# A change to a kernel

A Trainium2 kernel in raw Bass. Each change is traced through the code before it is run; then its result is given, and at the end why.

## The inputs

From the reference program:

~~~python
D_MODEL = 1024
BATCH = 1
SEQ = 256
DEPTH = 1
HEAD_DIM = 64
N_HEADS = 4
BRANCH_W = N_HEADS * HEAD_DIM
N_BRANCH = 4
Q_BLOCK = 128
CMP_BLOCK = 32
SEL_BLOCK = 64
SEL_TOPK = 16
NSA_WINDOW = 512
SWA_WINDOW = 128
SWA_KV_HEADS = 2
RET_CHUNK = 128
RMS_EPS = 1e-6
LN_EPS = 1e-5
NEG_INF = -1e30
TINY = 1e-30
FORCED_SCORE = 1e4
IN_WIDTHS = (
    BRANCH_W, 6 * HEAD_DIM, 3 * N_HEADS, BRANCH_W,
    BRANCH_W, SWA_KV_HEADS * HEAD_DIM, SWA_KV_HEADS * HEAD_DIM, BRANCH_W,
    BRANCH_W, BRANCH_W, BRANCH_W, BRANCH_W,
    BRANCH_W, BRANCH_W, BRANCH_W, BRANCH_W,
)
IN_W = sum(IN_WIDTHS)
IN_OFFSETS = tuple(int(v) for v in np.cumsum(IN_WIDTHS)[:-1])
DEPTH_2 = 2
N_A_LAYERS = DEPTH_2 // 2
N_B_LAYERS = DEPTH_2 - N_A_LAYERS
CONV_WIDTH = 31
DIFF_HEADS = 8
DIFF_HEAD_DIM = 64
DIFF_V_DIM = 2 * DIFF_HEAD_DIM
ROT_DIM = DIFF_HEAD_DIM // 4
ROPE_THETA = 500000.0
MEM_TOKENS = 256
MEM_HEADS = 4
MEM_HEAD_DIM = D_MODEL // MEM_HEADS
SUBLN_EPS = 1e-5
def setup_inputs(seed=0):
    out = dict(first_inputs(seed))
    for name, value in second_inputs(seed + 1).items():
        if name != "x":
            out[name + "_2"] = value
    return out
def setup_inputs(seed=0):
    import zlib
    import numpy as np
    out = dict(_drawn_inputs(seed))
    spreads = {}
    factors = {'b_ada': 3.063,
     'norm_g': 3.098,
     'cmp_pos': 8.0,
     'sink': 8.0,
     'norm_mix_2': 3.468,
     'norm_mem_2': 8.0,
     'norm_ffn_2': 3.117,
     'norm_final_2': 2.963,
     'conv_b_pw1_2': 5.93,
     'conv_ln_g_2': 2.907,
     'conv_ln_b_2': 5.5,
     'conv_b_pw2_2': 3.209,
     'kv_norm_2': 4.857,
     'diff_lambda_k1_2': 4.685,
     'diff_lambda_k2_2': 5.248,
     'diff_subln_g_2': 6.195}
    for name, (base, spread) in spreads.items():
        noise = np.random.default_rng([zlib.crc32(name.encode()), seed]).standard_normal(out[name].shape)
        drawn = base * np.exp(spread * noise) if base else spread * noise
        out[name] = jnp.asarray(drawn.astype(out[name].dtype))
    for name, factor in factors.items():
        out[name] = (out[name] * factor).astype(out[name].dtype)
    return out
~~~

## The kernel

This version passes the check below. Parts that the changes do not touch are left out, as marked.

~~~python
from contextlib import ExitStack
import numpy as np
import concourse.bass as bass
from concourse import mybir
F32 = mybir.dt.float32
F32R = mybir.dt.float32r
I32 = mybir.dt.int32
ALU = mybir.AluOpType
ACT = mybir.ActivationFunctionType
AX = mybir.AxisListType
P = 128
D = 1024
S = 256
NT = S // P
KT = D // P
# ... lines 16 to 27 left out
CK, CN = 4, 512
# ... lines 29 to 42 left out
N_VECTOR_ROWS = sum(n for *_, n in VECTORS.values())
# ... lines 44 to 94 left out
def weight_plan(w):
# ... lines 96 to 125 left out
    values = [chunk for c in range(0, D, CN) for chunk in chunks(w["mem_w_v_2"][0], KT, [(c, CN)])]
    plan.extend(values[:2])
# ... lines 128 to 147 left out
    plan.extend(values[2:])
# ... lines 149 to 189 left out
class Ring:
    def __init__(self, name, tensors):
        self.name, self.tensors, self.at, self.keys = name, tensors, {}, []
    def take(self, key):
        if key not in self.at:
            self.at[key] = len(self.keys)
            self.keys.append(key)
# ... lines 197 to 201 left out
    def before(self, key):
        i = self.at.get(key, 0) - len(self.tensors)
        return self.free(self.keys[i]) if i >= 0 else None
class Operand:
    def __init__(self, name, parts, before=None):
        self.name, (self.high, self.low, *parts), self.before = name, parts, before
# ... lines 208 to 214 left out
class Kernel:
    N_RAW, N_SPLIT = 4, 3
# ... lines 217 to 240 left out
    def pair(self, name, tiles, n=S, at=None):
        step = 4 * tiles * n
        return tuple(self.sb(f"{name}_{part}", [P, tiles, n], F32R, None if at is None else at + i * step)[:, :, :]
                     for i, part in enumerate(("high", "low")))
# ... lines 245 to 280 left out
    def layout(self):
# ... lines 282 to 292 left out
        self.H_mem, self.H_ffn = ([ops[f"{name}{layer}"] for layer in range(2)] for name in ("mem", "ffn"))
# ... lines 294 to 330 left out
        self.norms = {
            ("mem", 0): Norm(self, "mem0", self.H_mem[0]), ("ffn", 0): Norm(self, "ffn0", self.H_ffn[0]), ("after", 0): Norm(self, "kv", self.H_kv),
            ("q", 1): Norm(self, "q", self.H_q, "kv"), ("mem", 1): Norm(self, "mem1", self.H_mem[1]), ("ffn", 1): Norm(self, "ffn1", self.H_ffn[1]),
# ... lines 334 to 404 left out
def weave(tasks, fill=(), limit=3, ahead=False):
# ... lines 406 to 418 left out
    drain(fill)
def interleave(lane, queues, fill, spread=False, ahead=False):
# ... lines 421 to 438 left out
    while more or any(tasks or active for tasks, _, active in queues):
# ... lines 440 to 444 left out
        else:
            drain(row)
# ... lines 447 to 450 left out
        drain(row)
def drain(gen):
    for _ in gen:
        pass
# ... lines 455 to 472 left out
def vec_split(k, n, gate=True):
    if n < len(k.split):
        i, j = k.split[n], n % k.N_SPLIT
        raw, (high, low) = raw_of(k, i), parts_of(k, i, j)
        k.vec.wait_ge(("weights high", i), ("weights", i), ("multiplied", n - k.N_SPLIT) if n >= k.N_SPLIT else None)
        k.vec.eng.tensor_tensor(low, raw, high.bitcast(F32), ALU.subtract).then_inc(*k.vec.tells("weights_low", ("weights low", i)))
        if gate and i + 1 < len(k.plan) and k.plan[i + 1][2][0] == "gate":
            vec_modulation(k, *k.plan[i + 1][2])
def vec_modulation(k, name, n, first):
# ... lines 482 to 484 left out
    for j in range(CK):
# ... lines 486 to 491 left out
        else:
            V.eng.scalar_tensor_tensor(total, raw[:, j, :], number, total, ALU.mult, ALU.add).then_inc(
                *V.tells("modulations", (name, n), ("weights low", i)))
# ... lines 495 to 505 left out
def pe_block(k, key, x, tiles, items, order=None, inside={}, early={}):
    pe = k.pe
    for b in range(1 + max(i[0] for i in items)):
        k.product.take((key, b))
    if order is None:
        order = [(first, items) for first in range(0, tiles, CK)]
    else:
        order = [(first, [i for i in items if i[0] in mine]) for first, mine in order]
    started = set()
    for step, (first, part) in enumerate(order):
        i = pe.chunk
        high, low = parts_of(k, k.split[i], i % k.N_SPLIT)
        pe.wait_ge(("weights low", k.split[i]), x.ready(first // CK))
        n = 0
        for b, off, t, col, w in part:
            bank = k.product.of((key, b))
            if b not in started:
                pe.wait_ge(k.product.before((key, b)))
            for j, kt in enumerate(range(first, min(first + CK, tiles))):
                for xs, ws in ((x.low, high), (x.high, low), (x.high, high)):
                    if t is None:
                        a, r, wide = ws[:, j, col:col + P], xs[:, kt, :], S
                    else:
                        a, r, wide = xs[:, kt, t * P:(t + 1) * P], ws[:, j, col:col + w], w
                    mm = pe.eng.matmul(bank[:, off:off + wide], a, r, start=b not in started, stop=True, skip_group_check=True)
                    started.add(b)
                    n += 1
                    if (step, n) in early:
                        mm.then_inc(*pe.tells("products", early[step, n]))
                    if (step, n) in inside:
                        inside[step, n]()
                if pe.between and (t is not None or j % 2):
                    next(pe.between, None)
        pe.chunk += 1
        mm.then_inc(*pe.tells("products", ("products", key, step), ("products", key), ("multiplied", i), x.taken(first // CK)))
        yield step
def tokens(w=CN):
    return [(t, 0, t, 0, w) for t in range(NT)]
FEATURES = [(i // 2, S * (i % 2), None, P * i, P) for i in range(CK)]
def pe_apart(k, key, ring, x):
# ... lines 546 to 548 left out
    for step, first in enumerate(range(0, KT, CK)):
        i = pe.chunk
        pe.chunk += 1
        high, low = parts_of(k, k.split[i], i % k.N_SPLIT)
        pe.wait_ge(("weights low", k.split[i]), x.ready(step))
        for b in range(CK):
# ... lines 555 to 557 left out
            for j in range(CK):
                pe.eng.matmul(bank[:, :].rearrange("p (i n) -> p i n", n=S), high[:, j, column], x.parts[:, :, first + j, :], start=first + j == 0,
                              stop=True, skip_group_check=True)
                mm = pe.eng.matmul(bank[:, 0:S], low[:, j, column], x.high[:, first + j, :], start=False, stop=True, skip_group_check=True)
# ... lines 562 to 566 left out
def pe_columns(k, key, x, tiles, inside={}, early={}):
    return pe_block(k, key, x, tiles, tokens(), None, inside, early)
def pe_square(k, key, x, inside={}):
    return pe_block(k, key, x, KT, [(2 * n + t, 0, t, 0, CN) for n in range(2) for t in range(NT)],
                    [(first, (2 * n, 2 * n + 1)) for first in range(0, KT, CK) for n in range(2)], inside)
# ... lines 572 to 577 left out
def turned_views(k, key, x, tile0, t, n=CK):
    at = slice(tile0, tile0 + n)
    hi, lo = (v[:, at, t * P:(t + 1) * P] for v in (x.high, x.low))
# ... lines 581 to 585 left out
def vec_turn(k, key, x, tile0, t, n=CK, scale=None):
    hi, lo, ps = turned_views(k, key, x, tile0, t, n)
    k.vec.wait_ge(x.free(tile0 // CK), ("turned", key), ("operand high", key))
    if scale is None:
        low = k.vec.eng.tensor_tensor(lo, ps, hi.bitcast(F32), ALU.subtract)
    else:
        low = k.vec.eng.scalar_tensor_tensor(lo, ps, scale, hi.bitcast(F32), ALU.mult, ALU.subtract)
    low.then_inc(*k.vec.tells("operand_low", x.ready(tile0 // CK), k.small.free(key)))
# ... lines 594 to 603 left out
        g.wait_ge(g.last)
        g.eng.tensor_scalar(root, root, scale, None, ALU.mult).then_inc(*g.tells("roots", ("root", key)))
class Norm:
    def __init__(self, k, name, x=None, of=None):
        self.k, self.name, self.x, self.of = k, name, x, of or name
    def views(self, n, t):
        at = slice(n * CN, (n + 1) * CN)
        return self.k.X[:, t, at], self.k.HN[:, t, at], self.k.gains[0][:, at]
    def act(self, n, t):
        x, A, k = self.views(n, t)[0], self.k.act, self.k
        sums = k.stat(("sums", self.name), 2 * NT)
        i = n * NT + t
        A.wait_ge(A.last, ("x", self.of, n, t))
        A.eng.activation(k.junk[:, :], x, ACT.Square, accum_out=sums[:, i:i + 1]).then_inc(*A.tells("squares", ("squares", self.name)))
    def pool_finish(self):
        g, k = self.k.pool, self.k
        sums, mean = k.stat(("sums", self.name), 2 * NT), k.stat(("mean", self.name), NT)
        g.wait_ge(g.last, ("squares", self.name))
        g.eng.tensor_tensor(mean, sums[:, 0:NT], sums[:, NT:2 * NT], ALU.add).then_inc(*g.tells("pool_steps"))
        g.wait_ge(g.last)
        g.eng.tensor_scalar(mean, mean, 1.0 / D, RMS_EPS, ALU.mult, ALU.add).then_inc(*g.tells("pool_steps"))
        g.wait_ge(g.last)
        g.eng.tensor_tensor(self.roots(), mean, k.half[:, 0:NT], ALU.pow).then_inc(*g.tells("roots", ("root", self.name)))
    def roots(self):
        return self.k.stat(("roots", self.name), NT)
    def root(self, t):
        return self.roots()[:, t:t + 1]
    def pe_turn(self, n, b):
        k, key = self.k, (self.name, n, b)
        bank = k.small.take(key)
        k.pe.wait_ge(("x", self.of, n, 0), ("x", self.of, n, 1), k.small.before(key))
        for j in range(2):
            c = (CK * n + 2 * b + j) * P
            for t in range(NT):
                tr = k.pe.eng.transpose(bank[:, j * S + t * P:j * S + (t + 1) * P], k.X[:, t, c:c + P], k.ident)
        tr.then_inc(*k.pe.tells("turned", ("turned", key)))
    def pe_behind(self, step, n, places):
        return {(step, at): lambda b=b: self.pe_turn(n, b) for b, at in enumerate(places)}
    def turned(self, n, b):
        for j in range(2):
            f = CK * n + 2 * b + j
            yield self.x.high[:, f, :], self.x.low[:, f, :], self.k.small.of((self.name, n, b))[:, j * S:(j + 1) * S], self.k.vcol[self.name][:, f:f + 1]
    def act_turn(self, n):
        A = self.k.act
        for b in range(2):
            key = (self.name, n, b)
            A.wait_ge(self.x.free(n), ("turned", key))
            for hi, _, ps, gain in self.turned(n, b):
                A.eng.activation(hi, ps, ACT.Copy, scale=gain).then_inc(*A.tells("operand_high", ("operand high", key)))
    def act_squares(self, n):
        for t in range(NT):
            self.act(n, t)
    def vec_turn(self, n):
        V = self.k.vec
        for b in range(2):
            key = (self.name, n, b)
            V.wait_ge(self.x.free(n), ("turned", key), ("operand high", key))
            for hi, lo, ps, gain in self.turned(n, b):
                V.eng.scalar_tensor_tensor(lo, ps, gain, hi.bitcast(F32), ALU.mult, ALU.subtract).then_inc(
                    *V.tells("operand_low", self.x.ready(n), self.k.small.free(key)))
WIDE_PLACES, NARROW_PLACES = (9, 13), (16, 24)
def pe_add_to_x(k, key, x, norm, inside={}):
    for _ in pe_square(k, key, x, {**inside, **norm.pe_behind(3, 0, WIDE_PLACES)}):
        yield
def act_split_memory(k, layer, what):
    of, high = (k.mem_keys, k.keys_high) if what == "keys" else (k.mem_values, k.values_high)
    k.act.wait_ge(k.act.last, (f"mem {what}", layer))
    k.act.eng.activation(high[:, :, :], of[:, :, :], ACT.Copy).then_inc(*k.act.tells("memory_high", (f"{what} high", layer)))
def vec_split_memory(k, layer, what):
    of, high, low = (k.mem_keys, k.keys_high, k.keys_low) if what == "keys" else (k.mem_values, k.values_high, k.values_low)
# ... lines 674 to 680 stand in the diff
        if layer is not None and step in SPLIT_MEMORY:
            act_split_memory(k, layer, SPLIT_MEMORY[step])
        if step == 3:
            norm.act_turn(0)
            norm.act_squares(0)
        yield
def vec_add_to_x(k, key, norm, layer=None):
    for step in range(4):
        if step == 3:
            for t in range(NT):
                vec_add(k, (key, t), ("products", key, 2), norm, 0, t)
        vec_chunk(k)
        if layer is not None and step in SPLIT_MEMORY:
            vec_split_memory(k, layer, SPLIT_MEMORY[step])
        if step == 3:
            norm.vec_turn(0)
            for t in range(NT):
                vec_add(k, (key, 2 + t), ("products", key, 3), norm, 1, t)
        yield
def vec_add(k, bank, done, norm, n, t, scale=None, *ready):
    V, x, ps = k.vec, k.X[:, t, n * CN:(n + 1) * CN], k.product.of(bank)[:, :]
    V.wait_ge(done, *ready)
    if scale is None:
        add = V.eng.tensor_tensor(x, x, ps, ALU.add)
    else:
        add = V.eng.scalar_tensor_tensor(x, ps, scale, x, ALU.mult, ALU.add)
    add.then_inc(*V.tells("x_sums", ("x", norm.name, n, t), k.product.free(bank)))
ROWS = {"norm_g": 0, "shift": KT, "scale": 2 * KT}
def pool_condition(k):
    w, g = k.w, k.pool
    for name, vector in (("norm_g", w["norm_g"][0]), ("shift", w["b_ada"][0, 0:D]), ("scale", w["b_ada"][0, D:2 * D])):
        g.eng.dma_start(k.cond_rows[ROWS[name]:ROWS[name] + KT, :], vector.rearrange("(k p) -> k p", p=P)).then_inc(*k.landed("load_rows", "condition rows"))
    g.eng.memset(k.gate[:, :], 0.0).then_inc(*g.tells("pool_steps"))
    g.wait_ge(g.last)
    g.eng.dma_start(k.gate[0:1, :], w["b_ada"][0:1, 2 * D:3 * D]).then_inc(*k.landed("load_gate_bias", "gate bias"))
    pool_inverse_root(k, "first", k.stat(("sums", "first"), NT), D, RMS_EPS, "first squares")
    at = 0
    for source, row, n in VECTORS.values():
        vector = w[source] if row is None else w[source][row]
        g.eng.dma_start(k.vector_rows[at:at + n, :], vector.rearrange("(k p) -> k p", p=P)).then_inc(*k.landed("load_vectors", "vectors"))
        at += n
    g.ended("condition")
    g.wait_ge(*k.all_ended("condition"))
def pe_first_columns(k, q):
    key, sums = ("columns", q), modulation_sums(k, "first", q)
    bank = k.small.take(key)
    k.pe.wait_ge(("first", q), "common rest" if q == QUARTERS - 1 else "common", k.small.before(key))
    for j in range(4):
        mm = k.pe.eng.matmul(bank[:, j:j + 1], sums[:, j * P:(j + 1) * P], k.ones[:, 0:1], start=j == 0, stop=True, skip_group_check=True)
    mm.then_inc(*k.pe.tells("columns", key))
def pe_scale_and_turn_x(k):
    bank = k.small.take(("x", 0))
    k.pe.wait_ge("first diagonal", k.small.before(("x", 0)))
    for j in range(2):
        for t in range(NT):
            at = j * S + t * P
            mm = k.pe.eng.matmul(bank[:, at:at + P], k.X[:, t, j * P:(j + 1) * P], k.first_diagonal[:, t, :], start=at == 0, stop=True, skip_group_check=True)
    mm.then_inc(*k.pe.tells("turned", ("x turned", 0)))
def pe_turn_x(k, q):
    bank = k.small.take(("x", q))
    k.pe.wait_ge("scaled x", k.small.before(("x", q)))
    for j in range(2):
        for t in range(NT):
            c = (2 * q + j) * P
            tr = k.pe.eng.transpose(bank[:, j * S + t * P:j * S + (t + 1) * P], k.scaled_x[:, t, c:c + P], k.ident)
    tr.then_inc(*k.pe.tells("turned", ("x turned", q)))
def pe_warm(k, n):
    k.pe.wait_ge("zeros")
    for _ in range(n):
        k.pe.eng.matmul(k.product.tensors[-1][:, 0:S], k.zeros[:, 0:P], k.zeros[:, P:P + S], start=True, stop=True, skip_group_check=True)
# ... lines 751 to 763 left out
def pe_first_block(k):
    pe, begun = k.pe, set()
    items = [("d_qk", *item) for item in FEATURES] + [("d_vz", b, 0, t, CN, CN) for b, _, t, _, _ in tokens()]
    for name, b, *_ in items:
        k.product.take((name, b))
    for q in range(QUARTERS):
# ... lines 770 to 773 left out
        for n, (name, b, off, t, col, w) in enumerate(items):
            if n == CK:
                pe.wait_ge(("weights", k.split[i], "values"))
# ... lines 777 to 836 left out
def vec_first_low(k, q):
    V, at, of = k.vec, slice(q % 2 * 2, q % 2 * 2 + 2), slice(2 * q, 2 * q + 2)
    V.wait_ge(("first high", q))
    V.eng.tensor_tensor(k.H_first.low[:, of, :], k.whole[:, at, :], k.H_first.high[:, of, :].bitcast(F32), ALU.subtract).then_inc(
# ... lines 841 to 880 left out
def act_values(k, key, vt, zt, *ready):
    A, w_v, w_z, branch = k.act, vt.shape[-1], zt.shape[-1], key[0]
    for t in range(NT):
        bank = k.product.of((key, t))
        A.wait_ge(("products", key, 1), *ready)
        A.eng.activation(vt[:, t, :], bank[:, 0:w_v], ACT.Copy).then_inc(*A.tells("values", branch + "_v"))
        A.eng.activation(zt[:, t, :], bank[:, w_v:w_v + w_z], ACT.Tanh, scale=0.5).then_inc(*A.tells("values", (branch + "_z", t)))
# ... lines 888 to 933 left out
def pe_mix_keys(k, key, slot, v, h, done, values, *events):
    bank, vh, mm = k.small.take(key), slice(h * HD, (h + 1) * HD), k.pe.eng.matmul
    k.pe.wait_ge(done, values, k.small.before(key))
# ... lines 937 to 956 left out
def turned_y_views(k, branch):
    x = k.y_op[branch]
    hi, lo = (v.rearrange("p k (t n) -> p t k n", t=NT) for v in (x.high, x.low))
# ... lines 960 to 1083 left out
    sp, sums, after = turned.of(key), k.small.take(("c sums", h)), table(k, "after")
# ... lines 1085 to 1133 left out
def pe_softmax(k, name, q, kk_of, v_of, heads, t, queries, values):
# ... lines 1135 to 1145 left out
    pe.wait_ge(("turned rows", key), values, k.small.before((key, "mixed")))
# ... lines 1147 to 1217 left out
def pe_compressed(k):
# ... lines 1219 to 1234 left out
    b0, b1 = k.small.take("cmp keys"), k.small.take("cmp values")
    pe.wait_ge("cmp hidden", "cmp hidden 4", "cmp_w2", k.small.before("cmp keys"), k.small.before("cmp values"))
    pe.eng.matmul(b0[0:HD, 0:NC], k.cmp_w2[0:HD, :], hid[0:HD, :], start=True, stop=True).then_inc(*pe.tells("compressed", "cmp keys"))
    pe.eng.matmul(b1[0:NH * NC, 0:HD], hid4[HD:P, :], k.cmp_w2[HD:P, :], start=True, stop=True).then_inc(*pe.tells("compressed", "cmp values"))
    yield
    bank = k.small.take("cmp scores")
    pe.wait_ge("cmp keys copied", k.small.before("cmp scores"))
# ... lines 1242 to 1256 left out
    pe.wait_ge("cmp turned copied", "cmp values copied", k.small.before("cmp mixed"))
# ... lines 1258 to 1278 left out
def vec_compressed(k, y):
# ... lines 1280 to 1298 left out
    V.wait_ge("cmp keys")
    V.eng.tensor_scalar(kc[0:HD, :], k.small.of("cmp keys")[0:HD, 0:NC], 0.5, None, ALU.mult).then_inc(
        *V.tells("cmp_kv", "cmp keys copied", k.small.free("cmp keys")))
    V.wait_ge("cmp values", "block")
    V.eng.scalar_tensor_tensor(vc.rearrange("p (h d) -> p h d", d=HD), k.small.of("cmp values")[0:half, 0:HD].unsqueeze(1).broadcast_to((half, NH, HD)),
                               0.5, table(k, "block")[0:half, :].rearrange("p (h d) -> p h d", d=HD), ALU.mult, ALU.mult).then_inc(
        *V.tells("cmp_kv", "cmp values copied", k.small.free("cmp values")))
# ... lines 1306 to 1404 left out
def pe_branches(k):
    told = dict.fromkeys("abcd", 0)
    def fill():
        yield from pe_first_block(k)
        yield from pe_block(k, "c_qk", k.H_first, KT, FEATURES)
        yield from pe_columns(k, "c_vz", k.H_first, KT)
        yield from pe_block(k, "b_qk", k.H_first, KT, FEATURES[:3])
        yield from pe_block(k, "b_vz", k.H_first, KT, tokens(384))
        yield from pe_block(k, "a_vz", k.H_first, KT, tokens(2 * HD + 3 * NH + BW))
        yield from pe_block(k, "a_qk", k.H_first, KT, FEATURES)
# ... lines 1415 to 1539 left out
def pe_first_output(k):
    for n in range(D // CN):
        drain(pe_merge_branch(k, ORDER[-1], n))
# ... lines 1543 to 1546 left out
    drain(pe_square(k, "w_out", k.H_merged))
# ... lines 1548 to 1569 left out
def vec_first_output(k):
    V = k.vec
    k.fills["vec"] = vec_chunks(k, 8)
    for n in range(D // CN):
        drain(vec_merge_branch(k, ORDER[-1], n))
    for n in range(2):
        next(k.fills["vec"])
        vec_turn_merged(k, n)
    squares, means, roots = k.stat("first_squares", 4 * NT), k.stat("first_means", 2 * NT), k.two_roots
    s4 = squares.rearrange("p (s n t) -> p s n t", s=2, n=2)
    m1, m2, inverse = means[:, 0:NT], means[:, NT:2 * NT], k.stat("first_inverse", NT)
    blocks = [(n, t, slice(n * CN, (n + 1) * CN)) for n in range(2) for t in range(NT)]
    def normed(n):
        for _, t, at in blocks[NT * n:NT * n + NT]:
            V.wait_ge(V.last, ("first gain", 1))
            V.eng.tensor_tensor(k.HN[:, t, at], k.X[:, t, at], k.gains[1][:, at], ALU.mult).then_inc(*V.tells("gained"))
    for _ in range(3):
        vec_chunk(k)
    for n, t, at in blocks:
        bank, x, hn = ("w_out", 2 * n + t), k.X[:, t, at], k.HN[:, t, at]
        V.wait_ge(("products", "w_out", n + 2), "layer gate")
        V.eng.tensor_tensor(hn, k.product.of(bank)[:, :], k.gate[:, at], ALU.mult).then_inc(*V.tells("vec_steps", k.product.free(bank)))
        V.wait_ge(V.last)
        V.eng.tensor_tensor(x, x, hn, ALU.add).then_inc(*V.tells("x_sums", ("first x", 0, n, t)))
        if (n, t) == (0, NT - 1):
            vec_chunk(k)
    for n, t, at in blocks:
        x = k.X[:, t, at]
        V.wait_ge(("first gain", 0), ("first squared", 0, n, t))
        V.eng.tensor_tensor(x, x, k.gains[0][:, at], ALU.mult).then_inc(*V.tells("x_sums", ("first x", 1, n, t)))
    V.wait_ge(("first squares", 0))
    V.eng.tensor_tensor(m1, s4[:, 0, 0, :], s4[:, 0, 1, :], ALU.add).then_inc(*V.tells("vec_steps"))
    V.wait_ge(V.last)
    V.eng.tensor_scalar(m1, m1, 1.0 / D, RMS_EPS, ALU.mult, ALU.add).then_inc(*V.tells("first_means", ("first mean", 0)))
    V.wait_ge(V.last)
    V.eng.reciprocal(inverse, m1).then_inc(*V.tells("vec_steps"))
    normed(0)
    V.wait_ge(("first squares", 1))
    V.eng.tensor_tensor(m2, s4[:, 1, 0, :], s4[:, 1, 1, :], ALU.add).then_inc(*V.tells("vec_steps"))
    V.wait_ge(V.last)
    V.eng.tensor_tensor(m2, m2, inverse, ALU.mult).then_inc(*V.tells("vec_steps"))
    V.wait_ge(V.last)
    V.eng.tensor_scalar(m2, m2, 1.0 / D, RMS_EPS, ALU.mult, ALU.add).then_inc(*V.tells("first_means", ("first mean", 1)))
    normed(1)
    V.wait_ge(("first root", 0), ("first root", 1))
    V.eng.tensor_tensor(roots[:, NT:2 * NT], roots[:, 0:NT], roots[:, NT:2 * NT], ALU.mult).then_inc(*V.tells("two_roots", "two roots"))
    V.ended("first")
    V.wait_ge(*k.all_ended("first"))
def pe_memory_keys(k, layer, inside=({}, {}), in_values=({}, {})):
    for n in range(D // CN):
        yield from pe_block(k, ("keys", layer, n), k.mem_op, KT, FEATURES, inside=inside[n])
    for n in range(D // CN):
        yield from pe_columns(k, ("values", layer, n), k.mem_op, KT, in_values[n])
def act_keys_out(k, layer, n):
    A, key = k.act, ("keys", layer, n)
    for b in range(2):
        A.wait_ge(A.last, ("products", key, 1))
        A.eng.activation(k.mem_keys[:, 4 * n + 2 * b:4 * n + 2 * b + 2, :], k.product.of((key, b))[:, :].rearrange("p (k n) -> p k n", n=S),
                         ACT.Copy).then_inc(*A.tells("memory_kv", ("mem keys", layer), k.product.free((key, b))))
def act_values_out(k, layer, n):
    A, key = k.act, ("values", layer, n)
    A.wait_ge(("products", key, 1))
    for t in range(NT):
        A.eng.activation(k.mem_values[:, t, n * CN:(n + 1) * CN], k.product.of((key, t))[:, :], ACT.Copy).then_inc(
            *A.tells("memory_kv", ("mem values", layer), k.product.free((key, t))))
def act_memory_keys(k, layer, inside={}):
    for out in (act_keys_out, act_values_out):
        for n in range(D // CN):
            for step in range(2):
                act_chunk(k)
                if out is act_keys_out and (n, step) in inside:
                    inside[n, step]()
                if step:
                    out(k, layer, n)
                yield
# ... lines 1645 to 1660 stand in the diff
        (1, 8): lambda: pe_memory_mix(k, layer, 2), (1, 14): lambda: pe_memory_mix(k, layer, 3)}))
    pe.ended(("memory", layer))
def pe_memory_scores(k, layer, h):
    key, pe = ("mem", layer, h), k.pe
    bank = k.small.take((key, "scores"))
    pe.wait_ge(("mem q", layer, h), ("keys split", layer), k.small.before((key, "scores")))
    for t in range(NT):
        for j in range(MHT):
            kt = h * MHT + j
            for n, (q, keys) in enumerate(((k.q_low, k.keys_high), (k.q_high, k.keys_low), (k.q_high, k.keys_high))):
                mm = pe.eng.matmul(bank[:, t * S:(t + 1) * S], q[:, kt, t * P:(t + 1) * P], keys[:, kt, :],
                                   start=t + j + n == 0, stop=True, skip_group_check=True)
    mm.then_inc(*pe.tells("scores", ("scores", key)))
def pe_memory_turn(k, layer, h):
    key, pe = ("mem", layer, h), k.pe
    bank, s = k.small.take((key, "turned")), k.rows.of(key)[:, :].rearrange("p (t n) -> p t n", t=NT)
    pe.wait_ge(("shares", key), k.small.before((key, "turned")))
    for i, (j, t) in enumerate((j, t) for j in range(2) for t in range(NT)):
        tr = pe.eng.transpose(bank[:, i * P:(i + 1) * P], s[:, t, j * P:(j + 1) * P], k.ident)
    tr.then_inc(*pe.tells("turned", ("turned", key), k.rows.free(key)))
def pe_memory_mix(k, layer, h):
    key, pe = ("mem", layer, h), k.pe
    bank, (high, low) = k.small.take((key, "mixed")), shares_parts(k, layer, h)
    pe.wait_ge(("shares split", key), ("values split", layer), k.small.before((key, "mixed")))
    for f in range(MHT):
        c = (h * MHT + f) * P
        for j in range(2):
            for n, (values, p) in enumerate(((k.values_low, high), (k.values_high, low), (k.values_high, high))):
                mm = pe.eng.matmul(bank[:, f * S:(f + 1) * S], values[:, j, c:c + P], p[:, j, :],
                                   start=f + j + n == 0, stop=True, skip_group_check=True)
    mm.then_inc(*pe.tells("mixed", ("mixed", key), k.turned.free(key)))
def memory_q_views(k, layer, h):
    at = slice(2 * h, 2 * h + 2)
    return k.q_high[:, at, :], k.q_low[:, at, :], k.product.of((("mem q", layer, h // 2), h % 2))[:, :].rearrange("p (k n) -> p k n", n=S)
def act_memory_q(k, layer, h):
    A, (high, _, ps) = k.act, memory_q_views(k, layer, h)
    A.wait_ge(("products", ("mem q", layer, h // 2), 1))
    A.eng.activation(high, ps, ACT.Copy).then_inc(*A.tells("memory_q", ("mem q high", layer, h)))
def vec_memory_q(k, layer, h):
    V, (high, low, ps) = k.vec, memory_q_views(k, layer, h)
    V.wait_ge(("mem q high", layer, h))
    V.eng.tensor_tensor(low, ps, high.bitcast(F32), ALU.subtract).then_inc(
        *V.tells("memory_q_low", ("mem q", layer, h), k.product.free((("mem q", layer, h // 2), h % 2))))
def shares_parts(k, layer, h):
    high = k.turned.of(("mem", layer, h))[:, :].bitcast(F32R).rearrange("p (j n) -> p j n", n=S)
    return high, k.H_mem[layer].low[:, CK + h % 2 * 2:CK + h % 2 * 2 + 2, :]
def act_memory_turned(k, layer, h):
    A, key = k.act, ("mem", layer, h)
    k.turned.take(key)
    A.wait_ge(A.last, ("turned", key), k.turned.before(key))
    A.eng.activation(shares_parts(k, layer, h)[0], k.small.of((key, "turned"))[:, :].rearrange("p (j n) -> p j n", n=S), ACT.Copy).then_inc(
        *A.tells("turned_rows", ("shares high", key)))
def vec_memory_turned(k, layer, h):
    V, key = k.vec, ("mem", layer, h)
    high, low = shares_parts(k, layer, h)
    V.wait_ge(("shares high", key), k.turned.before(key))
    V.eng.tensor_tensor(low, k.small.of((key, "turned"))[:, :].rearrange("p (j n) -> p j n", n=S), high.bitcast(F32), ALU.subtract).then_inc(
        *V.tells("turned_low", ("shares split", key), k.small.free((key, "turned"))))
def act_memory_exp(k, layer, h):
    A, key, scales = k.act, ("mem", layer, h), k.stat(("scales", layer), NT)
    s = k.rows.of(key)[:, :].rearrange("p (t n) -> p t n", t=NT)
    ps = k.small.of((key, "scores"))[:, :].rearrange("p (t n) -> p t n", t=NT)
    neg, sums = k.stat(("neg", key), NT), k.stat(("sums", key), NT)
    A.wait_ge(("tops", key), ("scales", layer), k.rows.before(key))
    for t in range(NT):
        A.eng.activation(s[:, t, :], ps[:, t, :], ACT.Exp, bias=neg[:, t:t + 1], scale=scales[:, t:t + 1], accum_out=sums[:, t:t + 1]).then_inc(
            *A.tells("exps", ("exp", key), k.small.free((key, "scores"))))
def act_memory(k, layer):
    A, norm = k.act, k.norms["mem", layer]
    def turned(h):
        act_memory_turned(k, layer, h)
    act_chunk(k)
# ... lines 1733 to 1754 stand in the diff
    act_attended(k, layer, 2)
    act_attended(k, layer, 3)
    drain(out)
    A.ended(("memory", layer))
    A.wait_ge(*k.all_ended(("memory", layer)))
def attended_views(k, layer, h):
    o, at = k.o_mem[layer], slice(h * MHT, (h + 1) * MHT)
    return o.high[:, at, :], o.low[:, at, :], k.small.of((("mem", layer, h), "mixed"))[:, :].rearrange("p (k n) -> p k n", n=S)
def act_attended(k, layer, h):
    hi, _, ps = attended_views(k, layer, h)
    k.act.wait_ge(("mixed", ("mem", layer, h)))
    k.act.eng.activation(hi, ps, ACT.Copy).then_inc(*k.act.tells("operand_high", ("attended high", layer, h)))
def vec_attended(k, layer, h):
    hi, lo, ps = attended_views(k, layer, h)
    k.vec.wait_ge(("mixed", ("mem", layer, h)), ("attended high", layer, h))
    k.vec.eng.tensor_tensor(lo, ps, hi.bitcast(F32), ALU.subtract).then_inc(
        *k.vec.tells("operand_low", k.o_mem[layer].ready(h // 2), k.small.free((("mem", layer, h), "mixed"))))
def vec_memory_tops(k, layer, h):
    V, key = k.vec, ("mem", layer, h)
    k.rows.take(key)
    ps = k.small.of((key, "scores"))[:, :].rearrange("p (t n) -> p t n", t=NT)
    top, neg = k.stat(("top", key), NT), k.stat(("neg", key), NT)
    V.wait_ge(("scores", key))
    V.eng.tensor_reduce(top, ps, AX.X, ALU.max).then_inc(*V.tells("vec_steps"))
    V.wait_ge(V.last, ("scales", layer))
    V.eng.tensor_tensor(neg, top, k.stat(("neg scales", layer), NT), ALU.mult).then_inc(*V.tells("tops", ("tops", key)))
def vec_memory_shares(k, layer, h):
    V, key = k.vec, ("mem", layer, h)
    s, sums, inv = k.rows.of(key)[:, :].rearrange("p (t n) -> p t n", t=NT), k.stat(("sums", key), NT), k.stat(("inv", key), NT)
    V.wait_ge(("exp", key))
    V.eng.reciprocal(inv, sums).then_inc(*V.tells("vec_steps"))
    V.wait_ge(V.last)
    V.eng.tensor_tensor(s, s, inv.unsqueeze(2).broadcast_to((P, NT, S)), ALU.mult).then_inc(*V.tells("shares", ("shares", key)))
def vec_memory(k, layer):
    V = k.vec
    norm, scale = k.norms["mem", layer], (D // MH) ** -0.5
# ... lines 1791 to 1796 stand in the diff
    V.wait_ge(V.last)
    V.eng.tensor_scalar(neg_scales, norm.roots(), -scale, None, ALU.mult).then_inc(*V.tells("scales", ("scales", layer)))
    vec_memory_q(k, layer, 0)
    vec_memory_q(k, layer, 1)
    vec_chunk(k)
    vec_memory_tops(k, layer, 0)
    vec_memory_tops(k, layer, 1)
# ... lines 1804 to 1821 stand in the diff
    vec_attended(k, layer, 2)
    vec_attended(k, layer, 3)
    drain(out)
    V.ended(("memory", layer))
    V.wait_ge(*k.all_ended(("memory", layer)))
def pool_memory(k, layer):
    k.norms["mem", layer].pool_finish()
    k.pool.ended(("memory", layer))
    k.pool.wait_ge(*k.all_ended(("memory", layer)))
FULL = FF // CN
def pe_feed(k, layer):
    pe, norm, H, hidden = k.pe, k.norms["ffn", layer], k.H_ffn[layer], k.hidden[layer]
    wide2 = FEATURES + [(b + 2, *item) for b, *item in FEATURES]
    for step in pe_block(k, ("both", layer), H, KT, wide2, [(first, banks) for first in range(0, KT, CK) for banks in ((0, 1), (2, 3))],
                         norm.pe_behind(0, 1, NARROW_PLACES)):
        if step == 1:
            key = ("ffn roots", layer)
            bank = k.small.take(key)
            pe.wait_ge(("ffn diagonal", layer), k.small.before(key))
            pe.eng.matmul(bank[:, 0:S], k.ones, k.ffn_diagonal[:, :, :].rearrange("p t n -> p (t n)"), start=True, stop=True).then_inc(
                *pe.tells("spread", key))
    for n in range(1, FULL):
        drain(pe_apart(k, ("ffn gate", layer, n), k.product, H))
        drain(pe_apart(k, ("ffn up", layer, n), k.small, H))
    drain(pe_block(k, ("ffn last", layer), H, KT, FEATURES))
    after = k.norms["after", layer]
    for n in range(D // CN):
        early = {((FT - 1) // CK, 3 * ((FT - 1) % CK + 1)): ("first tokens", layer)} if n == 1 and not after.x else {}
        for step in pe_columns(k, ("down", layer, n), hidden, FT, early=early):
            if n == 1 and step == 0 and after.x:
                for b in range(2):
                    after.pe_turn(0, b)
        if n == 0:
            pe.ended(("down", layer))
    pe.mark(("ffn end", layer))
def mid_view(slot, b):
    return slot[:, 2 * b:2 * b + 2, :]
def act_feed(k, layer, beside=None):
    A, norm, beside = k.act, k.norms["ffn", layer], iter(beside or ())
    def gates(n, banks):
        slot = k.mids.of((layer, n))
        for b in range(len(banks)):
            at = mid_view(slot, b)
            A.wait_ge(("scaled", layer, n, b))
            A.eng.activation(at, at, ACT.Silu).then_inc(*A.tells("gated", ("gated", layer, n, b)))
    def ups(n, nb):
        slot = k.mids.of((layer, n))
        for b in range(nb):
            f = CK * n + 2 * b
            A.wait_ge(("hidden", layer, f))
            A.eng.activation(k.hidden[layer].high[:, f:f + 2, :], mid_view(slot, b), ACT.Copy).then_inc(
                *A.tells("operand_high", ("hidden high", layer, f)))
    for step in range(4):
        act_chunk(k)
        if step == 0:
            norm.act_turn(1)
            norm.act_squares(1)
        if step == 2:
            gates(0, (0, 1))
        if step == 3:
            ups(0, 2)
    next(beside, None)
    for n in range(1, FULL):
        act_chunk(k)
        if n > 1:
            ups(n - 1, 2)
        act_chunk(k)
        act_chunk(k)
        gates(n, (0, 1))
        act_chunk(k)
# ... lines 1892 to 1897 left out
    after = k.norms["after", layer]
# ... lines 1899 to 1911 left out
def vec_feed(k, layer, beside=None):
# ... lines 1913 to 1920 left out
    def ups(n, done, banks):
        slot = k.mids.of((layer, n))
        for b, bank in enumerate(banks):
            f, hidden = CK * n + 2 * b, k.hidden[layer]
            at, ps = mid_view(slot, b), k.product.of(bank)[:, :].rearrange("p (k n) -> p k n", n=S)
            hi, lo = hidden.high[:, f:f + 2, :], hidden.low[:, f:f + 2, :]
# ... lines 1927 to 1946 left out
    def ups_of_last(n):
# ... lines 1948 to 1957 left out
        for b in range(2):
            f, at = CK * n + 2 * b, mid_view(slot, b)
            V.wait_ge(("hidden", layer, f), ("hidden high", layer, f))
            V.eng.tensor_tensor(hidden.low[:, f:f + 2, :], at, hidden.high[:, f:f + 2, :].bitcast(F32), ALU.subtract).then_inc(
# ... lines 1962 to 1994 left out
    after = k.norms["after", layer]
# ... lines 1996 to 2012 left out
    after = k.norms["after", layer]
# ... lines 2014 to 2057 left out
def pe_gated(k, f):
# ... lines 2059 to 2067 left out
    mm.then_inc(*pe.tells("products", ("products", key), ("weights low", i), k.H_conv.taken(0), k.H_conv.taken(1)))
# ... lines 2069 to 2083 left out
def pe_conv(k):
# ... lines 2085 to 2113 left out
    drain(fill)
    pe.ended("conv")
    drain(pe_add_to_x(k, "pw2", k.H_ln, k.norms["mem", 0]))
# ... lines 2117 to 2122 left out
def act_conv(k):
# ... lines 2124 to 2205 left out
    drain(fill)
    A.ended("conv")
    drain(act_add_to_x(k, k.norms["mem", 0], 0))
    A.wait_ge(*k.all_ended("conv"))
def vec_conv(k):
# ... lines 2211 to 2297 left out
    for h in range(2):
# ... lines 2299 to 2302 left out
        V.eng.tensor_tensor(o.low[:, at, :], y[:, at, :], o.high[:, at, :].bitcast(F32), ALU.subtract).then_inc(*V.tells("operand_low", o.ready(h)))
    drain(fill)
    V.ended("conv")
    drain(vec_add_to_x(k, "pw2", k.norms["mem", 0], 0))
# ... lines 2307 to 2405 left out
def pe_differential(k):
# ... lines 2407 to 2421 left out
    def fill():
# ... lines 2423 to 2432 left out
        drain(project)
    filling = fill()
    drain(queries(0))
    next(filling)
    pe.wait_ge(("k heads", 1), "diff values")
# ... lines 2438 to 2475 left out
def act_differential(k):
# ... lines 2477 to 2488 left out
    for step in range(4):
# ... lines 2490 to 2495 left out
        if step >= 2:
            n = step - 2
            for t in range(NT):
                bank = ("w_v", 2 * n + t)
                A.wait_ge(("root", "kv"), ("products", "w_v", step))
                A.eng.activation(k.vals[:, t, n * CN:(n + 1) * CN], k.product.of(bank)[:, 0:CN], ACT.Copy, scale=k.norms["after", 0].root(t)).then_inc(
                    *A.tells("diff_values", "diff values", k.product.free(bank)))
# ... lines 2503 to 2509 left out
    def fill():
# ... lines 2511 to 2536 left out
        drain(project)
# ... lines 2538 to 2574 left out
def vec_differential(k):
# ... lines 2576 to 2599 left out
    def fill():
# ... lines 2601 to 2610 left out
        drain(project)
    filling = fill()
    drain(queries(0))
# ... lines 2614 to 2702 left out
def sp_program(k):
# ... lines 2704 to 2708 left out
    values = None
    for i, (pieces, _, into) in enumerate(k.plan):
        if into == ("whole", 0):
            sp.eng.dma_start(k.common[:, rest], w["common_constants"][:, rest]).then_inc(*k.landed("load_common_rest", "common rest"))
        if into[0] == "whole":
# ... lines 2714 to 2717 left out
            values = i, n, slot[:, :, CN:2 * CN], pieces[1][0]
        else:
            n = k.raw_at[i]
            slot = chunk_view(k, k.w_raw[n % k.N_RAW], i)
            sp.wait_ge(("weights low", k.in_raw[n - k.N_RAW]) if n >= k.N_RAW else None)
# ... lines 2723 to 2735 left out
            if values:
                of, n, dst, src = values
                sp.eng.dma_start(dst, src).then_inc(*k.landed(f"load_values{n}", ("weights", of, "values")))
                values = None
# ... lines 2740 to 2779 left out
    arrays.update(common_constants=common, first_constants=first)
# ... lines 2781 to 2787 left out
~~~

## The check

Each version is built for the chip and then run in the instruction-level simulator with its race detector on. The run must end, and the outputs must be finite and agree with the reference within bounds. A version can fail by a data race, a semaphore race, a deadlock, NaN or inf, wrong values, a read of memory that it has not written, or a refusal by the build. The simulator fills memory that was never written with NaN and refuses most reads of bytes that still belong to an earlier tile.

## Change 1, to the kernel above

~~~diff
--- before.py
+++ after.py
@@ -674,7 +674,7 @@
     k.vec.wait_ge((f"{what} high", layer))
     k.vec.eng.tensor_tensor(low[:, :, :], of[:, :, :], high[:, :, :].bitcast(F32), ALU.subtract).then_inc(
         *k.vec.tells("memory_low", (f"{what} split", layer)))
-SPLIT_MEMORY = {1: "keys", 2: "values"}
+SPLIT_MEMORY = {1: "keys"}
 def act_add_to_x(k, norm, layer=None):
     for step in range(4):
         act_chunk(k)
@@ -1645,16 +1645,12 @@
 def pe_memory(k, layer):
     pe, norm = k.pe, k.norms["mem", layer]
     drain(pe_block(k, ("mem q", layer, 0), k.H_mem[layer], KT, FEATURES, inside=norm.pe_behind(0, 1, NARROW_PLACES)))
-    second = pe_block(k, ("mem q", layer, 1), k.H_mem[layer], KT, FEATURES)
-    next(second)
-    pe_memory_scores(k, layer, 0)
-    pe_memory_scores(k, layer, 1)
-    drain(second)
-    pe_memory_turn(k, layer, 0)
-    pe_memory_turn(k, layer, 1)
-    pe_memory_scores(k, layer, 2)
+    drain(pe_block(k, ("mem q", layer, 1), k.H_mem[layer], KT, FEATURES, inside={
+        (0, 20): lambda: pe_memory_scores(k, layer, 0), (0, 32): lambda: pe_memory_scores(k, layer, 1),
+        (1, 24): lambda: pe_memory_turn(k, layer, 0), (1, 36): lambda: pe_memory_turn(k, layer, 1)}))
     pe_memory_mix(k, layer, 0)
     pe_memory_mix(k, layer, 1)
+    pe_memory_scores(k, layer, 2)
     pe_memory_scores(k, layer, 3)
     drain(pe_add_to_x(k, ("mem out", layer), k.o_mem[layer], k.norms["ffn", layer], {
         (0, 12): lambda: pe_memory_turn(k, layer, 2), (0, 22): lambda: pe_memory_turn(k, layer, 3),
@@ -1733,22 +1729,23 @@
     norm.act_turn(1)
     norm.act_squares(1)
     act_chunk(k)
+    act_split_memory(k, layer, "values")
     act_memory_q(k, layer, 0)
     act_memory_q(k, layer, 1)
     act_chunk(k)
     act_memory_exp(k, layer, 0)
     act_memory_exp(k, layer, 1)
     act_chunk(k)
-    act_memory_q(k, layer, 2)
     turned(0)
     turned(1)
+    act_memory_q(k, layer, 2)
     act_memory_q(k, layer, 3)
+    act_attended(k, layer, 0)
+    act_attended(k, layer, 1)
     act_memory_exp(k, layer, 2)
-    act_attended(k, layer, 0)
     out = act_add_to_x(k, k.norms["ffn", layer])
+    act_memory_exp(k, layer, 3)
     next(out)
-    act_attended(k, layer, 1)
-    act_memory_exp(k, layer, 3)
     turned(2)
     turned(3)
     next(out)
@@ -1791,6 +1788,7 @@
     vec_chunk(k)
     norm.vec_turn(1)
     vec_chunk(k)
+    vec_split_memory(k, layer, "values")
     scales, neg_scales = k.stat(("scales", layer), NT), k.stat(("neg scales", layer), NT)
     V.wait_ge(V.last, ("root", norm.name))
     V.eng.tensor_scalar(scales, norm.roots(), scale, None, ALU.mult).then_inc(*V.tells("vec_steps"))
@@ -1804,18 +1802,18 @@
     vec_memory_shares(k, layer, 0)
     vec_memory_shares(k, layer, 1)
     vec_chunk(k)
-    vec_memory_q(k, layer, 2)
     vec_memory_turned(k, layer, 0)
     vec_memory_turned(k, layer, 1)
+    vec_memory_q(k, layer, 2)
     vec_memory_q(k, layer, 3)
-    vec_memory_tops(k, layer, 2)
-    vec_memory_shares(k, layer, 2)
     vec_attended(k, layer, 0)
     vec_attended(k, layer, 1)
+    vec_memory_tops(k, layer, 2)
     vec_memory_tops(k, layer, 3)
+    vec_memory_shares(k, layer, 2)
+    vec_memory_shares(k, layer, 3)
     out = vec_add_to_x(k, ("mem out", layer), k.norms["ffn", layer])
     next(out)
-    vec_memory_shares(k, layer, 3)
     vec_memory_turned(k, layer, 2)
     vec_memory_turned(k, layer, 3)
     next(out)
~~~

### Trace

1. The hunks in order.
   - `SPLIT_MEMORY` loses step 2. The high/low split of `k.mem_values` into `values_high`/`values_low` leaves `act_add_to_x` and `vec_add_to_x`.
   - `pe_memory`: `pe_memory_scores` 0/1 move inside step 0 of block `("mem q", layer, 1)`, at matmuls 20 and 32. `pe_memory_turn` 0/1 move inside step 1, at 24 and 36. Scores 2 moves after mixes 0/1. Small PSUM ring order changes.
   - `act_memory`: values split added; turned 0/1 before `act_memory_q` 2; attended 0/1 before exp 2; exp 3 before `next(out)`.
   - `vec_memory`, first hunk: values split added after the second chunk.
   - `vec_memory`, second hunk: turned 0/1 before `vec_memory_q` 2; attended before tops 2; shares 3 before `out`.

2. Values split. ScalarE waits `k.act.last, ("mem values", layer)`, and VectorE waits `("values high", layer)`. The first reader, `pe_memory_mix`, waits `("values split", layer)`. On VectorE the split sits before shares 0, so it precedes mix 0. Both parts are written before use, under the same names. The wait in the mix closes this hunk.

3. Scores inside step 0. A FEATURES block has 4 items, each with 4 `j` and 3 products, so 48 matmuls per step. Hooks 20 and 32 exist. Scores 0 waits `("mem q", layer, 0)`, which `vec_memory_q(0)` raises from block 0's products. VectorE reaches it after two chunks and the values split, so it needs nothing from matmuls 21 to 48. Scores write their own small banks while the block writes product banks, and the `start` flags therefore clear different banks.

4. Small ring. After the change the order is norm turns (1,0), (1,1), scores 0, 1, turned 0, 1, mixed 0, 1, scores 2, 3, turned 2, 3, mixed 2, 3. The ring length is left out. With four banks, as `pe_apart` over CK banks suggests, mixed 0 waits for the exp of scores 0, scores 2 for `vec_memory_turned(0)`, and turned 2 for `vec_attended(0)`. All of these come from instructions not behind the waiter.

5. Could turn 0 at (1, 24) deadlock? It waits `("shares", key)`. VectorE issues shares 0 and 1 before its fourth chunk. They need exp 0/1, which need scores 0/1 in step 0. Even if the fourth chunk is the weight of step 1, no arrow leads back from these to step 1. Turn 1 at 36 is alike. No cycle.

6. Where do the turned shares go? `shares_parts` gives `low` as `k.H_mem[layer].low[:, CK + h % 2 * 2:CK + h % 2 * 2 + 2, :]`. For h = 0 that is feature tiles 4 and 5 of `H_mem.low`, and for h = 1 tiles 6 and 7. This is the operand that block `("mem q", layer, 1)` is multiplying. Is that block finished with it when VectorE writes?

7. Step 1 of that block has `first` = 4, so `kt` runs 4 to 7, and its first product in each triple is `(x.low, high)` reading `xs[:, kt, :]`. Item 0 is matmuls 1 to 12, item 1 is 13 to 24, item 2 is 25 to 36, item 3 is 37 to 48. The hook at 24 fires after item 1. Matmuls 25 and 28 then read `H_mem.low` tiles 4 and 5, and 37 and 40 read them again.

8. The writer's chain: transposes after matmul 24 raise `("turned", key)`; `act_memory_turned` waits for it and raises `("shares high", key)`; `vec_memory_turned(0)` waits `("shares high", key), k.turned.before(key)` and writes `low`. None of that follows matmul 25 or later. Per the Trainium skill's TensorE page, matmuls complete in program order, so the turned event covers matmuls 1 to 24 and nothing behind it. `k.turned.before(key)` concerns the `high` buffer's ring slot and an earlier head's mix, not this block's reads of `H_mem`.

9. What ordered it before? The turns stood after `drain(second)`, so their completion implied all 48 matmuls were done. `vec_memory_q(2)`, which waits on `("mem q high", layer, 2)` and so on products of step 1, also stood ahead of `vec_memory_turned(0)`. The diff moves it behind. Both fences are gone. ScalarE's `act_memory_q(2)` has likewise moved behind turned 0/1.

10. Could a chunk wait restore the order? `vec_split(n)` waits `("multiplied", n - 3)`. VectorE has issued four chunks in this phase before turned 0, and block 0 and block 1 consume four. With a lead of L chunks, the fourth waits for the multiply of the step 3 - L places before block 1's step 1. Only L = 3 would wait for step 1 itself. The definition of `vec_chunk` and the lead are left out.

11. Does the printed code speak to L? With L = 3 the first chunk of `vec_memory` would wait for all of block 0's step 0 before `norm.vec_turn(1)`. The hooks `NARROW_PLACES` (16, 24) in that same step exist so that `ready(1)` is available before step 1. That fits L of 0 to 2, where the fourth chunk waits at most for block 1's step 0. This is an inference, not a printed line. ScalarE's fourth `act_chunk` is similarly placed and gives the same reading.

12. Head 1: turn 1 at 36 lets VectorE write tiles 6 and 7 while item 3 (matmuls 43 and 46) reads them. Same fault, shorter window.

13. Remaining places. Attended 0/1 wait on `("mixed", …)`, issued after the block. Exp 3 waits tops 3, which VectorE issues before shares 3; scores 3 is ahead of `mem out` on TensorE. Shares 2/3 thus complete without any step of `mem out`. Turn 2 at (0, 12) finds its shares. No cycle appears here.

14. Weighing. The values split and the reordered ring are closed by named waits. The write of `H_mem.low` tiles 4 to 7 under unfinished matmuls of the same operand has no printed ordering, and a race detector would report it before values are compared. The remaining doubt is the unseen chunk lead and whether it hides a wait on step 1. The forecast is a data race in SBUF between VectorE and TensorE during the first memory layer.

Verdict before the run: it fails with a data race (chance of passing: 12 in 100).

### Result

The version failed with a data race.

~~~text
RaceCondition: Single-core race (core 0)
WRITE(H_51) without proper synchronization with prior op READ(H_51) which is PE instruction #2192, but this WRITE is only synchronized with PE instructions through #2175.
Prior Instruction I-4958 :  PE Matmult out=[dt.float32@product3_set+256:[[512, 128], [1, 256]]] in=[dt.float32r@H_51_set+3072:[[4096, 128], [1, 256]], dt.float32r@w_high2_64_set+384:[[2056, 128], [1, 128]]] start_tensor_calc=False stop_tensor_calc=True tile_size=(128, 128) tile_position=(0, 0) 
Current Instruction I-5311 : DVE TensorTensor wait:S[turned_rows]>=11 out=[dt.float32r@H_51_set+3072:[[4096, 128], [1, 512]]] in=[dt.float32@small2_set:[[512, 128], [1, 512]], dt.float32@mturned0_151_set:[[512, 128], [1, 512]]] op=AluOpType.subtract  update:S[turned_low]++1
~~~

## Trying a fix

Steps 6 to 9 found it. `H_51+3072` is low tile 4; #2192 is matmul 37 of step 1, #2175 the last transpose of head 0's turn. The VectorE write needs the block's final products event; waiting inside `vec_memory_turned` also covers step 12's head 1 and keeps both hooks.

~~~diff
--- before.py
+++ after.py
@@ -1710,5 +1710,5 @@
     V, key = k.vec, ("mem", layer, h)
     high, low = shares_parts(k, layer, h)
-    V.wait_ge(("shares high", key), k.turned.before(key))
+    V.wait_ge(("shares high", key), k.turned.before(key), ("products", ("mem q", layer, 1), 1))
     V.eng.tensor_tensor(low, k.small.of((key, "turned"))[:, :].rearrange("p (j n) -> p j n", n=S), high.bitcast(F32), ALU.subtract).then_inc(
         *V.tells("turned_low", ("shares split", key), k.small.free((key, "turned"))))
~~~

The new event rises with matmul 48 of step 1, so every read of `H_mem.low` tiles 4 to 7 is complete before either head's write. Matmuls 25 to 48 and the second turn need only shares that VectorE has already issued, so no cycle forms; for heads 2 and 3 the event is long past. The remaining risk is a second fault from the moved values split or the small bank order, where the layout is left out. Chance of passing: 86 in 100.

The patched version passed the check.

The run confirms that the products event of the block closes the race and brings no deadlock; the patched version was not run on a chip. It cures the fault and keeps all the hooks. It gives up the overlap of the low subtract with the block's tail: head 0's last low read is matmul 40, yet its write waits for 48. Restoring `vec_memory_q(k, layer, 2)` ahead of `vec_memory_turned(k, layer, 0)` should give the same order, since that call waits on the block's final products through ScalarE; it would take back part of the change, and it was not run.

## Why change 1 failed

The deciding rule, that the write must follow every read of those bytes, is the message's. Before the change, `drain(second)` and `vec_memory_q(k, layer, 2)`, which waits on step 1's products through ScalarE, supplied that order. The Trainium skill's architecture overview calls unsynchronised access to one memory a real hazard, so a chip could read overwritten operands; not run.

The trace in hindsight. Steps 6 to 9 decided it and hold.

Steps 10 and 11 rested on the unprinted `vec_chunk` and lead. The result settles that no chunk wait ordered this write after step 1. Step 4's four-bank ring was a guess from left-out lines; the patched version, which keeps the reordered ring, shows no deadlock or race there in the simulator. Step 12's head 1 overlap follows from the printed lines but is not named by the message; the patched version orders it too, since the new wait stands in `vec_memory_turned` for every head.

To carry over. When work is moved from behind a block into the middle of it, check whether its results are stored over an operand that the block's remaining instructions, those of the same step included, still read, and which wait covers the last of those reads.
